# A change to a kernel

A Trainium2 kernel in raw Bass. Each change is traced through the code before it is run; then its result is given, and at the end why.

## The inputs

From the reference program:

~~~python
D_MODEL = 1024
BATCH = 1
SEQ = 256
DEPTH = 2
HEAD_DIM = 64
EPS = 1e-6
MLA_HEADS = 8
MLA_NOPE = 64
MLA_ROPE = 32
MLA_V = 64
Q_LORA = 384
KV_LORA = 256
ROPE_THETA = 10000.0
Q_BLOCK = 128
DIL_HEADS = 8
DIL_PATTERNS = ((128, 1), (512, 4), (2048, 16))
DIL_BLOCK = max(w // d for (w, d) in DIL_PATTERNS)
MOBA_HEADS = 16
MOBA_BLOCK = 256
MOBA_TOPK = 3
MOBA_QCHUNK = 16
D_FF = 4 * D_MODEL
PLE_DIM = 256
N_EVEN = (DEPTH + 1) // 2
N_ODD = DEPTH // 2
EVEN_IN = Q_LORA + KV_LORA + MLA_ROPE + 3 * DIL_HEADS * HEAD_DIM
EVEN_MIX = MLA_HEADS * MLA_V + DIL_HEADS * HEAD_DIM
ODD_MIX = MOBA_HEADS * HEAD_DIM
GRID_W = 64
CTX_LEN = 256
CONV_W = 1024
CONV_K = 3
N_HEADS = 8
N_KV_HEADS = 2
HEAD_DIM_2 = 128
GROUP = N_HEADS // N_KV_HEADS
ROPE_AXIS_DIM = HEAD_DIM_2 // 2
ROPE_PAIRS = ROPE_AXIS_DIM // 2
ATTN_SCALE = HEAD_DIM_2 ** -0.5
GLA_HEADS = 4
GLA_DK = D_MODEL // 2
GLA_DV = D_MODEL
GLA_DKH = GLA_DK // GLA_HEADS
GLA_DVH = GLA_DV // GLA_HEADS
GLA_RANK = 16
def setup_inputs(seed=0):
    out = dict(first_inputs(seed))
    for name, value in second_inputs(seed + 1).items():
        if name != "x":
            out[name + "_2"] = value
    return out
def setup_inputs(seed=0):
    import zlib
    import numpy as np
    out = dict(_drawn_inputs(seed))
    spreads = {}
    factors = {'e_cq_norm': 8.0,
     'e_ckv_norm': 5.026,
     'e_qn_nope': 8.0,
     'e_qn_rope': 8.0,
     'e_kn_nope': 8.0,
     'e_kn_rope': 8.0,
     'e_dil_qn': 5.114,
     'e_dil_kn': 5.759,
     'o_qn': 7.651,
     'o_kn': 5.922,
     'ple_norm': 6.004,
     'g_pre_2': 3.747,
     'g_post_2': 7.265,
     'q_norm_g_2': 200.0,
     'k_norm_g_2': 200.0,
     'b_decay_fwd_2': 64.0,
     'b_decay_bwd_2': 64.0,
     'gla_norm_g_2': 200.0,
     'b_gate_2': 8.0}
    for name, (base, spread) in spreads.items():
        noise = np.random.default_rng([zlib.crc32(name.encode()), seed]).standard_normal(out[name].shape)
        drawn = base * np.exp(spread * noise) if base else spread * noise
        out[name] = jnp.asarray(drawn.astype(out[name].dtype))
    for name, factor in factors.items():
        out[name] = (out[name] * factor).astype(out[name].dtype)
    return out
~~~

## The kernel

This version passes the check below. Parts that the changes do not touch are left out, as marked.

~~~python
from contextlib import ExitStack
import concourse.bass as bass
from concourse import mybir
F32 = mybir.dt.float32
F32R = mybir.dt.float32r
I32 = mybir.dt.int32
ALU = mybir.AluOpType
ACT = mybir.ActivationFunctionType
AX = mybir.AxisListType.X
P = 128
D = 1024
KC = D // P
S = 256
NT = S // P
EPS = 1e-6
RSQRT_SEED = float(0x5F3759DF)
BLK = 512
# ... lines 18 to 21 left out
ADA_W = 3 * D // (2 * FF_STEPS)
# ... lines 23 to 25 left out
Q_LORA, KV_LORA, ROPE, NOPE, HD = 384, 256, 32, 64, 64
# ... lines 27 to 31 left out
MLA_D = NOPE + ROPE
# ... lines 33 to 37 left out
        self.base, self.i = {}, 0
    def now(self, sem):
        return self.base.get(sem.name, 0)
    def next(self, sem, n=1):
        self.base[sem.name] = self.base.get(sem.name, 0) + n
        return self.base[sem.name]
# ... lines 44 to 62 left out
    def std(w, row=lambda i: 0, col=lambda i: 0):
# ... lines 64 to 78 left out
    for layer in range(2):
# ... lines 80 to 96 left out
GH, GDK, GDV, RANK = 4, 128, 256, 16
# ... lines 98 to 105 left out
TT = TOK // P
LEVELS = [P >> (n + 1) for n in range(7)]
TILES = {0: [2, 3, 0, 1], 1: [3, 2, 1, 0]}
# ... lines 109 to 113 left out
def second_plan(io):
# ... lines 115 to 122 left out
    for layer in range(2):
        w, n = io["w_in_2"][layer], layer
        def gated(name, b, br):
            return (f"{name}{n}", 1, [std(w, C_MG + b * D + half * BLK) for half in range(2)] + [std(br, half * BLK) for half in range(2)])
# ... lines 127 to 140 left out
def mixer_kernel(nc, io, out):
    plan = weight_plan(io) + second_plan(io)
    quads = [(name, sizes(q)) for name, _, qs in plan for q in qs]
    with ExitStack() as ctx:
        def sb(name, shape, dt=F32):
            return ctx.enter_context(nc.sbuf_tensor(name, shape, dt))
        def sem(name):
            return ctx.enter_context(nc.semaphore(name))
# ... lines 149 to 151 left out
        ATH = sb("ATH", [P, KC, 2 * S], F32R)
        ATL = sb("ATL", [P, KC, 2 * S], F32R)
# ... lines 154 to 158 left out
        bank = [ctx.enter_context(nc.psum_tensor(f"bank{b}", [P, BLK], F32)) for b in range(8)]
# ... lines 160 to 163 left out
        ident = cst("ident")
# ... lines 165 to 176 left out
        QKT = view(2 * 2 * S).rearrange("p (b n) -> p b n", b=2)
# ... lines 178 to 216 left out
        SPARE = sb("SPARE", [P, BLK])
        MOD = sb("MOD", [P, 2, 3 * KC, 2])
# ... lines 219 to 224 left out
        cond_sig, ada_used, ada_acc, ada_sums = (sem(n) for n in ("cond_sig", "ada_used", "ada_acc", "ada_sums"))
# ... lines 226 to 231 left out
        bank_free = [sem(f"bank_free{b}") for b in range(8)]
# ... lines 233 to 243 left out
        gated = sem("gated")
        zeroed = sem("zeroed")
        stored = sem("stored")
        BTH = sb("BTH", [P, KC, TOK], F32R)
        BTL = sb("BTL", [P, KC, TOK], F32R)
        TABLES = [[SPACE[:, 0:2 * KEYS], ARENA[:, a:a + 2 * KEYS]] for a in (NT * EVEN_IN + 4 * NT * MLA_D, NT * 3 * ODD_W + 4 * NT * MLA_D)]
        EBL = sb("EBL", [P, 2, TT])
        TMPA = sb("TMPA", [P, 1])[:, :]
        one = cst("ones")[:, 0:1]
        def at(base, n, pattern=None, **kw):
# ... lines 254 to 259 left out
        GBC = at(14848, 2 * D, "p (v n) -> p v n", v=2)
# ... lines 261 to 274 left out
        STATE = at(16384, 6 * GDV, "p (d s v) -> p d s v", d=2, s=3)
# ... lines 276 to 286 left out
        G = [at(base, 4 * TOK, "p (c n) -> p c n", c=4) for base in (10240, 4096)]
# ... lines 288 to 316 left out
        ada_taken, x_ss, x_diag, x_turned, x_val, x_new = (sem(n) for n in ("ada_taken", "x_ss", "x_diag", "x_turned", "x_val", "x_new"))
        o_done, o_squared, g_bc, g_bcast = (sem(n) for n in ("o_done", "o_squared", "g_bc", "g_bcast"))
        sig_done, bt_ready, inputs_ready, z_read = sem("sig_done"), sem("bt_ready"), sem("inputs_ready"), sem("z_read")
        tri_in, tri_ready = sem("tri_in"), sem("tri_ready")
        g_pre, g_logs, g_la, g_qb, g_kc, g_diff, g_exp = (sem(n) for n in ("g_pre", "g_logs", "g_la", "g_qb", "g_kc", "g_diff", "g_exp"))
        g_keys, g_kturned, g_kready, g_pair, g_level = (sem(n) for n in ("g_keys", "g_kturned", "g_kready", "g_pair", "g_level"))
        g_min, g_abs, g_normed, piece_out, z_out = (sem(n) for n in ("g_min", "g_abs", "g_normed", "piece_out", "z_out"))
        g_outer, g_state, g_att, g_out, g_rows, g_turned = (sem(n) for n in ("g_outer", "g_state", "g_att", "g_out", "g_rows", "g_turned"))
# ... lines 325 to 330 stand in the diff
            T = Tally()
            def load_modulation(layer, i, k):
                row, column = k % SLOTS * 2 * P, i * 2 * ADA_W + k // SLOTS * ADA_W
                src = io["w_ada_2"][layer][row:row + 2 * P, bass.ds(column, ADA_W)].rearrange("(c p) n -> p c n", p=P)
                sp.wait_ge(ada_used, T.next(ada_used))
                sp.dma_start(ADA[k % ADA_BUFS].rearrange("p (c n) -> p c n", c=2), src).then_inc(ada_landed[k % ADA_BUFS], 16)
            def load_table(layer, i):
                at = (T_DIL, T_MOBA)[layer] + 2 * i * KEYS
                if i >= 2:
                    sp.wait_ge(max_ready, layer * 2 * HEADS_E + 2 * (i - 1))
                elif layer:
                    sp.wait_ge(ada_sums, 1)
                sp.dma_start(TABLES[layer][i % 2], io["tables"][:, at:at + 2 * KEYS]).then_inc(table_in[i % 2], 16)
            def load_quads(qs, i, modulation=None, tables={}):
                for n, quad in enumerate(qs):
                    for slot, (w, row, column, k, width) in enumerate(quad):
                        for table in tables.get(n * SLOTS + slot, ()):
                            load_table(*table)
                        src = w[bass.ds(row(i), k * P), bass.ds(column(i), width)].rearrange("(c p) n -> p c n", p=P)
                        sp.wait_ge(lo_split, T.next(lo_split))
                        sp.dma_start(RAW[:, slot, 0:k * width].rearrange("p (c n) -> p c n", c=k), src) \
                            .then_inc(raw_landed[slot], 16)
                        if modulation is not None and n * SLOTS + slot in ADA_AFTER:
                            load_modulation(modulation, i, ADA_AFTER.index(n * SLOTS + slot))
# ... lines 355 to 361 stand in the diff
                elif name == "ukv":
                    load_quads(qs, 0, tables={3: [(0, 1)]})
# ... lines 364 to 371 left out
                else:
                    modulation = int(name[-1]) if name in ("ff0", "ff1") else None
# ... lines 374 to 377 left out
            for t in range(NT):
                sp.wait_ge(out_rows, t + 1)
                sp.dma_start(out[0][t * P:(t + 1) * P, :], h[:, t, :]).then_inc(stored, 16)
            sp.wait_ge(stored, 16 * NT)
        @block.gpsimd
        def _(pool):
            T = Tally()
            nc.gpsimd.memset(ZERO[:, :], 0.0).then_inc(zeroed, 1)
            def gla(layer):
                tq = TOK if layer == 0 else S
                steps = 4 + (len(LEVELS) - 1) * (tq // S) + 1
                for i in range(GH):
# ... lines 390 to 392 left out
                    nc.gpsimd.tensor_tensor(K2X, k, k, ALU.add).then_inc(g_kc, 1)
# ... lines 394 to 397 left out
                    nc.gpsimd.tensor_tensor(P1[:, 1, :, 0:tq], P1[:, 1, :, 0:tq], q, ALU.mult).then_inc(g_qb, 1)
# ... lines 399 to 402 left out
        def _(act):
# ... lines 404 to 410 left out
            def hi_unit(slot, k, width):
                act.wait_ge(raw_landed[slot], T.next(raw_landed[slot], 16))
                n = k * width
                nc.scalar.activation(WHI[:, slot, 0:n], RAW[:, slot, 0:n], ACT.Copy).then_inc(hi_split, 1)
            order = [q for _, q in quads] + [None]
            def segment(name, groups, work=lambda j, base: None, after={}):
                at = [n for n, _ in quads].index(name)
                n, qs = next((n, qs) for s, n, qs in plan if s == name)
                own = [q for q in quads if q[0] == name]
                nothing = lambda base: None
                def step(i, j, nxt):
                    base = T.now(gemm_step)
                    after.get((i, j, -1), nothing)(base)
                    for slot, (k, width) in enumerate(nxt or []):
                        if slot == SLOTS - 1:
                            work(j, base)
                        act.wait_ge(gemm_step, base + (slot + 1) * groups[j])
                        hi_unit(slot, k, width)
                        after.get((i, j, slot), nothing)(base)
                    if nxt is None:
                        work(j, base)
                    T.next(gemm_step, SLOTS * groups[j])
                for i in range(n):
                    T.i = i
                    for j in range(len(own)):
                        step(i, j, order[at] if j + 1 == len(own) and i + 1 < n else order[at + j + 1])
            def chunks_out(src, dst, gains=None):
                act.wait_ge(turned, T.next(turned))
                if gains is None:
                    nc.scalar.activation(dst, src[:, :].rearrange("p (c n) -> p c n", c=2), ACT.Copy).then_inc(chunk_val, 1)
# ... lines 441 to 456 left out
            def heads(pairs):
                def operands(i):
                    d, kind = pairs[i]
                    for par in range(2) if d == MLA_D else (i % 2,):
                        act.wait_ge(qk_turned, T.next(qk_turned))
                        nc.scalar.activation(QKT[0:d, par, 0:S], bank[par][0:d, 0:S], ACT.Copy)
                        nc.scalar.activation(QKT[0:d, par, S:2 * S], bank[par][0:d, S:2 * S], ACT.Copy,
                                             scale=GQK[0:d, kind:kind + 1]).then_inc(qk_ready, 1)
# ... lines 465 to 467 left out
                nc.scalar.activation(PIN.rearrange("p t n -> p (t n)"), bank[7][:, :], ACT.Copy).then_inc(p_val, 1)
# ... lines 469 to 598 left out
            for layer in range(2):
# ... lines 600 to 639 left out
                def gla_pair(i, p, *which):
                    if p:
                        act.wait_ge(g_level, (layer * GH + i) * (1 + len(LEVELS)) + 2 * p + 1)
                    for t in which:
                        if t >= nq:
                            continue
                        act.wait_ge(g_diff, T.next(g_diff))
                        for l in range(2):
                            dst, src = P2[:, l, t, :, :].rearrange("p k n -> p (k n)"), bank[t % 2][:, l * 2 * P:(l + 1) * 2 * P]
                            half = LEVELS[2 * p + l]
                            last = nc.scalar.activation(dst.rearrange("p (m e x) -> p m e x", e=2, x=half),
                                                        src.rearrange("p (e m x) -> p m e x", e=2, x=half), ACT.Exp)
                        last.then_inc(g_exp, 1)
# ... lines 653 to 657 left out
                def taken(q, u):
# ... lines 659 to 666 left out
                    nc.scalar.activation(dst, src, ACT.Copy, scale=scale).then_inc(piece_out, 1)
# ... lines 668 to 716 left out
                def sigmoid_g(b, rooms=G):
                    def work(j, base):
                        if j == 1 and b == 2:
                            act.wait_ge(z_read, layer + 1)
                        if j < 2 and b == 1:
                            act.wait_ge(bt_ready, layer * 10 + 3 + j)
                        if j < 2:
                            for c in range(4):
                                act.wait_ge(gemm_step, base + 4 * (SLOTS - 1) + c + 1)
                                nc.scalar.activation(rooms[j][:, c, 0:tq], bank[c][:, 0:tq], ACT.Sigmoid,
                                                     bias=col("b_gate_2", (layer * 3 + b) * KC + j * 4 + c)).then_inc(bank_free[c], 1)
                        if j == 1 and b == 1 and layer == 0:
                            act.wait_ge(inputs_ready, 2)
                            load_decay(1)
                            act.dma_start(MASK, io["mask"]).then_inc(mask_in, 16)
                    return work
                segment(f"mgc{layer}", [4] * 4, sigmoid_g(2, GC))
                def square_heads(room, count, w):
                    def work(j, base):
                        block = j
                        for c in range(count):
                            act.wait_ge(gemm_step, base + count * (SLOTS - 1) + c + 1)
                            nc.scalar.activation(room[:, bass.ds(block * 4 * TOK + c * TOK, w)], bank[c][:, 0:w], ACT.Square).then_inc(a_sq, 1)
# ... lines 740 to 762 left out
                def gate_taken(u):
                    act.wait_ge(gemm_step, steps1 + u + 1)
                    nc.scalar.activation(ZA[u][:, 0:tq], bank[7][:, 0:tq], ACT.Copy).then_inc(z_out, 1)
# ... lines 766 to 778 left out
                segment(f"mgb{layer}", [4] * 4, sigmoid_g(1, GA))
                def conv_z(j, base):
# ... lines 781 to 797 stand in the diff
                        o_square(v, t, 1)
                    if layer == 0:
# ... lines 800 to 806 left out
                def out_work(j, base):
                    if j == 0:
                        for n in range(nq):
                            act.wait_ge(gemm_step, base + nq * (SLOTS - 1) + n + 1)
                            o_square(n // 2, n % 2, 0)
# ... lines 812 to 818 stand in the diff
        @block.vector
        def _(dve):
# ... lines 821 to 824 left out
            weights = iter([(slot, k * width) for _, n, qs in plan for _ in range(n) for q in qs for slot, (k, width) in enumerate(sizes(q))])
            def lo(count, between=lambda: None):
                for _ in range(count):
                    slot, n = next(weights, (None, 0))
                    if n:
                        dve.wait_ge(hi_split, T.next(hi_split))
                        V.tensor_tensor(WLO[:, slot, 0:n], RAW[:, slot, 0:n], WHI[:, slot, 0:n], ALU.subtract).then_inc(lo_split, 1)
                    between()
# ... lines 833 to 858 left out
            def rows_out(dst, base, units, banks, width=BLK, scaled_by=None, squared=False):
                for t in range(NT):
# ... lines 861 to 868 left out
                    last.then_inc(bank_free[banks + t], 1)
                    T.next(bank_free[banks + t])
            def add_rows(base, units, cols, banks):
                for t in range(NT):
                    block_done(base, 0, units, t)
                    last = V.tensor_tensor(h[:, t, cols], h[:, t, cols], bank[banks + t][:, :], ALU.add)
                    last.then_inc(bank_free[banks + t], 1)
# ... lines 876 to 1159 left out
            for layer in range(2):
# ... lines 1161 to 1178 left out
                def modulation(i, k, c):
                    if c == 0:
                        dve.wait_ge(ada_landed[k % ADA_BUFS], T.next(ada_landed[k % ADA_BUFS], 16))
                    n = 2 * (k % SLOTS) + c
                    w = ADA[k % ADA_BUFS][:, c * ADA_W:(c + 1) * ADA_W]
                    for v in range(2):
                        a, s = ACC[v][:, bass.ds(i * 2 * ADA_W + k // SLOTS * ADA_W, ADA_W)], CTMP[:, 2 * n + v:2 * n + v + 1]
                        last = V.tensor_scalar(a, w, s, None, ALU.mult) if n == 0 else \
                            V.scalar_tensor_tensor(a, w, s, a, ALU.mult, ALU.add)
                    if c:
                        last.then_inc(ada_used, 1)
                    drain()
# ... lines 1191 to 1242 left out
                dve.wait_ge(ada_sums, T.next(ada_sums))
# ... lines 1244 to 1246 left out
                V.tensor_tensor(MOD[:, layer, late:3 * KC, :], bank[0][:, 0:2 * MOD_STEP].rearrange("p (c v) -> p c v", v=2),
                                b_ada[:, late:3 * KC, :].to_broadcast([P, MOD_STEP, 2]), ALU.add).then_inc(bank_free[0], 1)
# ... lines 1249 to 1258 left out
                for b in range(2):
# ... lines 1260 to 1268 left out
                    for t in range(NT):
                        n = 2 * (1 - b) + t
                        dve.wait_ge(bank_free[n], T.next(bank_free[n]) + 1)
# ... lines 1272 to 1297 left out
            def freed(ins, c):
                ins.then_inc(bank_free[c], 1)
                T.next(bank_free[c])
            for layer in range(2):
                tq = TOK if layer == 0 else S
                nq = tq // P
                sides = ((0, slice(0, S)), (1, slice(S, TOK)))
# ... lines 1305 to 1323 left out
                orders = [TILES[d] for d in range(2)]
# ... lines 1325 to 1361 left out
                def gla_place(m):
                    drain()
                    dve.wait_ge(g_level, T.next(g_level))
                    V.memset(TMPA, 0.0)
                    mask = MASK[:, m * P:(m + 1) * P].rearrange("p (o n) -> p o n", o=1).to_broadcast([P, nq, P])
# ... lines 1367 to 1382 stand in the diff
                    last.then_inc(g_state, 1)
                def gla_squares():
                    dve.wait_ge(g_out, T.next(g_out))
                    o = [bank[6 + t // 2][:, t % 2 * GDV:(t % 2 + 1) * GDV] for t in range(nq)]
# ... lines 1387 to 1396 left out
                def gla_rows():
                    o = [bank[6 + t // 2][:, t % 2 * GDV:(t % 2 + 1) * GDV] for t in range(nq)]
                    for t in range(nq):
                        last = V.tensor_scalar(ON[:, t, :], o[t], GR[:, t:t + 1], None, ALU.mult)
                    last.then_inc(g_rows, 1)
                def gla_gains(i):
                    for c in range(2):
                        dve.wait_ge(g_turned, T.next(g_turned))
                        last = V.tensor_scalar(VG[:, 0:nq, bass.ds(i * GDV + c * P, P)], bank[6 + c][:, 0:tq].rearrange("p (t n) -> p t n", t=nq),
                                               col("gla_norm_g_2", layer * 2 + c), None, ALU.mult)
                    last.then_inc(g_normed, 1)
                    drain()
                gla_min(6)
# ... lines 1410 to 1421 stand in the diff
                    gla_place(2)
                    gla_level(2, i)
# ... lines 1424 to 1446 left out
                gla_place(2)
                gla_level(2, GH - 1)
# ... lines 1449 to 1455 stand in the diff
                gla_place(5)
# ... lines 1457 to 1462 stand in the diff
                lo(1)
                gla_gains(GH - 1)
# ... lines 1465 to 1499 left out
                def gated(first, then=lambda n: None, rooms=G, gate=None):
                    def branch(n, c):
                        dve.wait_ge(bank_free[c], T.now(bank_free[c]) + 1)
                        y, o, g = Y[:, n * 4 + c, 0:tq], bank[c][:, 0:tq], rooms[n][:, c, 0:tq]
                        if first:
                            freed(V.tensor_tensor(y, g, o, ALU.mult), c)
                        else:
                            freed(V.tensor_tensor(WG[:, 0:tq], g, o, ALU.mult), c)
                            drain()
                            V.tensor_tensor(y, y, WG[:, 0:tq], ALU.add)
                            drain()
                    for n in range(2):
                        for c in range(4):
                            T.next(bank_free[c])
                        T.next(gemm_step, 4 * SLOTS)
                        if gate:
                            gate(n)
                        else:
                            lo(SLOTS)
                    for n in range(2):
                        groups(n, branch)
                        then(n)
                    drain()
# ... lines 1523 to 1528 left out
                def rotate(r):
# ... lines 1530 to 1533 left out
                    V.tensor_tensor(QS[:, r, 0:S], QS[:, r, 0:S], ROTW[:, r, :], ALU.add).then_inc(a_q, 1)
# ... lines 1535 to 1584 left out
                for c in range(TT):
                    dve.wait_ge(gemm_step, base + TT * (SLOTS - 1) + c + 1)
# ... lines 1587 to 1656 left out
                def weigh(v, t, half):
                    dve.wait_ge(o_squared, T.next(o_squared))
                    n, at = 4 * half + 2 * v + t, slice(half * BLK, (half + 1) * BLK)
                    V.tensor_tensor(OTMP[v][:, t, at], bank[n][:, :], GBC[:, v, at], ALU.mult).then_inc(bank_free[n], 1)
                    T.next(bank_free[n])
                def post(v):
                    V.tensor_tensor(OS, OSS[:, v, :, 0], OSS[:, v, :, 1], ALU.add)
                    drain()
                    V.tensor_scalar(OS, OS, EPS, None, ALU.add)
                    drain()
                    rsqrt(ORS, OS, nt1[:, 0:NT])
                    for t in range(NT):
                        V.scalar_tensor_tensor(rows[v][:, t, :], OTMP[v][:, t, :], ORS[:, t:t + 1], rows[v][:, t, :], ALU.mult, ALU.add) \
# ... lines 1670 to 1675 stand in the diff
                    weigh(1, 0, 1)
                    weigh(1, 1, 1)
# ... lines 1678 to 1696 left out
        def _(pe):
            T = Tally()
            mm, turn = nc.tensor.matmul, nc.tensor.transpose
# ... lines 1700 to 1705 left out
            def unit(slot, ready=None):
                pe.wait_ge(lo_split, T.next(lo_split) + SLOTS)
                if ready is not None:
                    pe.wait_ge(*ready)
            def rows_unit(slot, k, width, b0, c0, first, last, a, tok, acc, ready):
                unit(slot, ready)
                for t in range(NT):
                    if first and not acc:
                        pe.wait_ge(bank_free[b0 + t], T.next(bank_free[b0 + t]))
# ... lines 1715 to 1720 left out
            def rows_block(units, width, b0, chunk0=0, tok=0, ready=None, acc=False, a=(ATH, ATL), after={}):
                c0 = chunk0
                for u, (slot, k) in enumerate(units):
                    rows_unit(slot, k, width, b0, c0, u == 0, u == len(units) - 1, a, tok, acc, ready and ready[u])
                    c0 += k
                    if u in after:
                        after[u]()
# ... lines 1728 to 1735 left out
            def cols_block(ready=None, tok=0, width=S, after={}):
                for slot in range(SLOTS):
                    unit(slot, ready and ready[slot])
                    for j in range(BLK // P):
                        if slot == 0:
                            pe.wait_ge(bank_free[j], T.next(bank_free[j]))
# ... lines 1742 to 1749 left out
            std_units = [(s, 2) for s in range(SLOTS)]
# ... lines 1751 to 1769 left out
            def heads(pairs, stages, order):
                def operands(i):
                    room = stages[i % 2]
# ... lines 1773 to 1787 left out
                ready = next_ready()
                ready = [ready[1], ready[1], ready[2], ready[3]]
                for par in range(2):
                    pe.wait_ge(bank_free[par], T.now(bank_free[par]) + 1)
# ... lines 1792 to 1798 left out
                for par in range(2, 4):
                    pe.wait_ge(bank_free[par], T.now(bank_free[par]) + 1)
                for i in range(n + 1):
                    if i == n:
                        T.next(max_ready, 2)
                    if i < n:
                        apart = pairs[i][0] == MLA_D
                        for par in range(2):
# ... lines 1807 to 1810 left out
                            room = QKT[0:MLA_D, par, :] if apart else QKT[par * HD:(par + 1) * HD, i % 2, :]
                            q, k = room[:, 0:S], room[:, S:2 * S]
                            mm(bank[2 + par][:, 0:P], q[:, 0:P], k[:, 0:P], start=True, stop=True)
                            mm(bank[2 + par][:, P:KEYS], q[:, P:S], k, start=True, stop=True).then_inc(scored, 1)
# ... lines 1815 to 1824 left out
                    if i > 0:
# ... lines 1826 to 1828 left out
                        for par in range(2):
# ... lines 1830 to 1835 left out
                            mm(o[:, HD:2 * HD], p[:, 2 * P:KEYS], value(1, e + par), start=False, stop=True).then_inc(head_out, 1)
# ... lines 1837 to 1842 left out
            ready = next_ready()
# ... lines 1844 to 1847 left out
            for layer in range(2):
                if layer == 0:
# ... lines 1850 to 1854 left out
                    ready = next_ready()
# ... lines 1856 to 1864 left out
                    ready, turn_last = heads(dil + mla, [STAGE0, STAGE1[0]], (2, 3, 0, 1))
                else:
# ... lines 1867 to 1870 left out
                    ready, turn_last = heads(moba, [STAGE0, STAGE1[1]], (0, 1, 2, 3))
# ... lines 1872 to 1883 left out
                for i in range(FF_STEPS):
# ... lines 1885 to 1890 left out
                    for j in range(2):
                        ending = i == FF_STEPS - 1
                        if ending and j == 1:
                            ready = next_ready()
                        rows_block(std_units, BLK, 4 + 2 * j, tok=S, ready=hidden, acc=True, after={1: turn_first} if ending and j else {})
                        if ending:
                            for b in range(4 + 2 * j, 6 + 2 * j):
                                mm(bank[b][:, :], ZERO[0:1, 0:P], ZERO[0:1, :], start=False, stop=True, skip_group_check=True) \
                                    .then_inc(acc_open, 1)
                def modulation(v):
                    for n in range(MOD_STEP):
                        at = ((FF_STEPS - 1) * MOD_STEP + n) * P
                        last = mm(bank[0][:, 2 * n + v:2 * n + v + 1], ACC[v][:, at:at + P], cst("ones")[:, 0:1], start=True, stop=True)
                    return last
# ... lines 1905 to 1915 stand in the diff
                        if b < 4:
                            pe.wait_ge(bank_free[b], T.now(bank_free[b]) + 1)
                    for g in range(KC // 2):
                        for c in range(2 * g, 2 * g + 2):
                            for t in range(NT):
                                o = (c % 2) * S + t * P
                                last = mm(bank[XBANKS[v][g]][:, o:o + P], rows[v][:, t, c * P:(c + 1) * P], DIAGX[:, v, t, :], start=True, stop=True)
                        last.then_inc(x_turned, 1)
# ... lines 1924 to 1930 stand in the diff
            def cols_product(groups, rhs, width, b0=0, ready=None, wcols=BLK, after={}):
                rh, rl = rhs
                for slot in range(SLOTS):
                    unit(slot, ready and ready[slot])
                    for j in range(groups):
                        if slot == 0:
                            pe.wait_ge(bank_free[j], T.next(bank_free[j]))
                        for c in range(2):
                            w = slice(c * wcols + j * P, c * wcols + (j + 1) * P)
                            last = product(bank[j][:, 0:width], WHI[:, slot, w], WLO[:, slot, w], rh[:, 2 * slot + c, 0:width],
                                           rl[:, 2 * slot + c, 0:width], slot == 0 and c == 0, slot == SLOTS - 1 and c == 1)
                        last.then_inc(gemm_step, 1)
                    after.get(slot, lambda: None)()
            def rows_product(width, ready=None, after={}):
                for slot in range(SLOTS):
                    unit(slot, ready and ready[slot])
                    for t in range(TT):
                        if slot == 0:
                            pe.wait_ge(bank_free[t], T.next(bank_free[t]))
# ... lines 1950 to 1959 left out
            def keys_product(context, latent):
                pe.wait_ge(x_val, T.next(x_val, KC) - KC // 2)
                for slot in range(SLOTS):
                    unit(slot, context[slot])
                    for j, b in enumerate(XBANKS[1]):
                        if slot == 0:
                            pe.wait_ge(bank_free[b], T.next(bank_free[b]))
# ... lines 1967 to 1971 left out
                for slot in range(SLOTS):
                    pe.wait_ge(*latent[slot])
                    for j, b in enumerate(XBANKS[1]):
                        for c in range(2):
                            w = slice(c * BLK + j * P, c * BLK + (j + 1) * P)
# ... lines 1977 to 1991 stand in the diff
                    for t in range(nq):
                        if slot == 0:
                            pe.wait_ge(bank_free[t], T.next(bank_free[t]))
                        for c in range(2):
                            w, tk = slice(c * BLK, (c + 1) * BLK), slice(t * P, (t + 1) * P)
# ... lines 1997 to 2004 stand in the diff
                    for slot in range(SLOTS):
                        if t == tiles[0]:
# ... lines 2007 to 2016 left out
            for layer in range(2):
                tq = TOK if layer == 0 else S
                nq = tq // P
                AT, BT = (ATH, ATL), (BTH, BTL)
# ... lines 2021 to 2072 left out
                def gla_pair(i, p, *which):
                    for t in which:
                        if t >= nq:
                            continue
                        exps_done(i, 4 + p * nq + t - 1)
                        for d in range(2):
                            at0 = TRI_LEVEL + (2 * p + d) * 2 * P
                            columns = TRI[:, at0:at0 + 2 * P].rearrange("p (l k n) -> p l k n", l=2, k=2)
                            whole, first, apart = bank[t % 2][:, :], P // 2 * (1 - d), P // 2 * (1 + 2 * d)
                            o = bass.AP(whole.tensor, whole.offset + first, [list(whole.ap[0]), [2 * P, 2], [apart, 2], [1, P // 2]])
                            last = gla_sums(i, o, d, t, columns)
                        last.then_inc(g_diff, 1)
# ... lines 2085 to 2109 left out
                def gla_turn():
                    pe.wait_ge(g_keys, T.next(g_keys))
                    for d in range(2):
                        for t in range(TT):
                            last = turn(bank[4 + d][:, t * P:(t + 1) * P], P1[:, 0, d, t * P:(t + 1) * P], ident)
                    last.then_inc(g_kturned, 1)
                o = [bank[6 + t // 2][:, t % 2 * GDV:(t % 2 + 1) * GDV] for t in range(nq)]
                def values(i):
                    return [VG[:, t, bass.ds(i * GDV, GDV)] for t in range(TT)]
                def gla_outer(i):
# ... lines 2120 to 2130 stand in the diff
                        pe.wait_ge(g_normed, T.next(g_normed))
                    opened = set()
                    for n in range(1, TT):
                        pe.wait_ge(g_state, T.next(g_state))
                        for d in range(2):
                            t = TILES[d][n]
# ... lines 2137 to 2145 left out
                def gla_rows():
                    pe.wait_ge(g_rows, T.next(g_rows))
                    for c in range(2):
                        for t in range(nq):
                            last = turn(bank[6 + c][:, t * P:(t + 1) * P], ON[:, t, c * P:(c + 1) * P], ident)
                        last.then_inc(g_turned, 1)
                for b in (2, 3):
                    pe.wait_ge(bank_free[b], T.now(bank_free[b]) + 1)
# ... lines 2154 to 2164 left out
                gla_pair(0, 0, 0, 1)
                gla_turn()
                gla_pair(0, 0, 2, 3)
                columns(0, 3, 0)
# ... lines 2169 to 2177 stand in the diff
                    gla_scores(2, i)
                    pe.wait_ge(g_min, 2 * (layer * GH + i + 2))
                    pe.wait_ge(g_abs, 2 * (layer * GH + i + 2))
                    columns(i + 1, 0, 0)
                    gla_pair(i, 1, 2, 3)
# ... lines 2183 to 2200 left out
                    gla_pair(i + 1, 0, 2, 3)
                    value_tile(i + 1, 3)
                    gla_rows()
                    columns(i + 1, 3, 0)
# ... lines 2205 to 2213 stand in the diff
                gla_pair(i, 1, 2, 3)
                columns(GH, 0, 1)
                gla_scores(3, i)
                gla_pair(i, 2, 0, 1)
# ... lines 2218 to 2225 left out
                gla_scores(7, i)
                columns(GH, 2, 1)
# ... lines 2228 to 2246 stand in the diff
                    mm(o, cst("rot"), q, start=True, stop=True).then_inc(a_rot, 1)
                def key_sums():
                    pe.wait_ge(a_sq, T.next(a_sq, AKV))
                    for n in range(AKV * TT):
                        last = mm(bank[4][:, AH * nq + n:AH * nq + n + 1], SQK[:, n * P:(n + 1) * P], one_col, start=True, stop=True)
# ... lines 2252 to 2336 left out
                gate_unit(7, 1)
                gated(branch_ready())
# ... lines 2339 to 2345 stand in the diff
                    turn_x(1)
INV_TURN = float(1.0 / (2.0 * 3.141592653589793))
# ... lines 2348 to 2383 left out
    half = ROPE // 2
# ... lines 2385 to 2439 left out
~~~

## The check

Each version is built for the chip and then run in the instruction-level simulator with its race detector on. The run must end, and the outputs must be finite and agree with the reference within bounds. A version can fail by a data race, a semaphore race, a deadlock, NaN or inf, wrong values, a read of memory that it has not written, or a refusal by the build. The simulator fills memory that was never written with NaN and refuses most reads of bytes that still belong to an earlier tile. The race detector takes semaphore waits and drains, with what follows from them, as order. Queue order serves between TensorE's matmuls and transposes, except in the row-tile case below; on another engine it does not order a compute instruction's write after an earlier compute instruction's read, whatever the distance. It also counts as data races, when nothing orders them, two engines on one PSUM bank and 32-partition quadrant, reads included; two matmuls from different row tiles of one tiling mode into one bank and quadrant; and two Pool instructions in which different Q7 cores both read or both write the same 16 partitions, the cores being counted from each operand's start partition. A wait on an engine's compute instruction covers its earlier compute instructions. Most reads of SBUF or PSUM bytes last written under another tensor's name are refused, padding included.

## Change 1, to the kernel above

~~~diff
--- before.py
+++ after.py
@@ -325,6 +325,9 @@
         a_sq, a_sums, a_stored, a_diag, a_bc, a_gain, a_rot, a_q, a_score = (sem(n) for n in ("a_sq", "a_sums", "a_stored", "a_diag", "a_bc", "a_gain", "a_rot", "a_q", "a_score"))
         a_max, a_exp, a_norm, a_turned, a_pt, a_out = (sem(n) for n in ("a_max", "a_exp", "a_norm", "a_turned", "a_pt", "a_out"))
         out_rows = sem("out_rows")
+        g_short, g_rows_out, g_rows_in = sem("g_short"), sem("g_rows_out"), sem("g_rows_in")
+        GROWS = SPARE[0:2 * KC, 0:P]
+        gate_store = nc.dram_tensor("gate_store", (2, KC, 2, P), F32, kind="Internal").ap()
         block = ctx.enter_context(nc.Block())
         @block.sync
         def _(sp):
@@ -355,7 +358,17 @@
             for half in range(2):
                 columns = slice(half * BLK, (half + 1) * BLK)
                 sp.dma_start(h[:, :, columns], io["x"][0][:, columns].rearrange("(t p) n -> p t n", p=P)).then_inc(x_in[half], 16)
+            def load_gate_rows(layer, sides):
+                sp.wait_ge(g_bc, layer + 1)
+                sp.dma_start(gate_store[layer].rearrange("c v n -> (c v) n"), GROWS).then_inc(g_rows_out, 16)
+                sp.wait_ge(bt_ready, layer * 10 + 6)
+                sp.wait_ge(g_rows_out, 16 * (layer + 1))
+                for v in range(sides):
+                    row = gate_store[layer][:, v, :].rearrange("(o c) n -> o c n", o=1).to_broadcast([P, KC, P])
+                    sp.dma_start(GBC[:, v, :].rearrange("p (c n) -> p c n", c=KC), row).then_inc(g_rows_in, 16)
             for name, n, qs in plan:
+                if name in ("out0", "out1"):
+                    load_gate_rows(int(name[-1]), 2 - int(name[-1]))
                 if name == "uq":
                     sp.dma_start(CAUSAL, io["tables"][:, T_CAUSAL:T_CAUSAL + KEYS]).then_inc(causal_in, 16)
                     load_quads(qs, 0, tables={3: [(0, 0)]})
@@ -781,17 +794,16 @@
                     if j == 3:
                         sigmoid_z(SIGC, 1)(j, base)
                 segment(f"conv{layer}", [4] * 4, conv_z)
-                segment(f"mga{layer}", [4] * 4, sigmoid_g(0))
+                def gate_rows(base):
+                    act.wait_ge(g_short, layer + 1)
+                    nc.scalar.activation(GROWS, bank[4][0:2 * KC, 0:P], ACT.Copy).then_inc(g_bc, 1)
+                segment(f"mga{layer}", [4] * 4, sigmoid_g(0), {(0, 0, 1): gate_rows})
                 tiles = [(1, 0), (1, 1), (0, 0), (0, 1)][4 - nq:]
                 def o_square(v, t, half):
                     if half:
                         act.drain()
                     nc.scalar.activation(JUNK[:, v, t * BLK:(t + 1) * BLK], bank[4 * half + 2 * v + t][:, :], ACT.Square, scale=D ** -0.5,
                                          accum_out=OSS[:, v, t, half:half + 1]).then_inc(o_squared, 1)
-                def gate_rows(base):
-                    for b in range(nq):
-                        act.wait_ge(g_bc, T.next(g_bc))
-                        nc.scalar.activation(GBC[:, b // 2, b % 2 * BLK:(b % 2 + 1) * BLK], bank[4 + b][:, :], ACT.Copy).then_inc(bank_free[4 + b], 1)
                 def early_tiles(base):
                     for v, t in tiles[:-1]:
                         act.wait_ge(o_done, T.next(o_done))
@@ -812,7 +824,7 @@
                     else:
                         act.wait_ge(gemm_step, base + SLOTS)
                         o_square(0, 1, 1)
-                segment(f"out{layer}", [nq, 1], out_work, {(0, 0, 0): gate_rows, (0, 1, -1): early_tiles})
+                segment(f"out{layer}", [nq, 1], out_work, {(0, 1, -1): early_tiles})
                 if layer == 0:
                     x_affine(1, 1)
                     new_squares(0)
@@ -1367,16 +1379,16 @@
                     V.copy_predicated(ATT[:, 0:tq].rearrange("p (t n) -> p t n", t=nq), mask,
                                       bank[4 + m % 2][:, 0:tq].rearrange("p (t n) -> p t n", t=nq)).then_inc(g_att, 1)
                 def gla_states():
+                    dve.wait_ge(g_outer, T.next(g_outer))
+                    V.tensor_copy(STATE[:, :, 0, :], bank[4][:, :].rearrange("p (d v) -> p d v", d=2)).then_inc(g_state, 1)
+                    drain()
                     dve.wait_ge(g_qb, T.next(g_qb))
                     dve.wait_ge(g_outer, T.next(g_outer))
-                    for d in range(2):
-                        last = V.tensor_copy(STATE[:, d, 0, :], bank[4 + d][:, 0:GDV])
+                    for d, o in enumerate(orders):
+                        last = V.scalar_tensor_tensor(STATE[:, d, 1, :], STATE[:, d, 0, :], EBL[:, d, o[1]:o[1] + 1], bank[5][:, d * GDV:(d + 1) * GDV], ALU.mult, ALU.add)
                     last.then_inc(g_state, 1)
                     drain()
-                    for d, o in enumerate(orders):
-                        last = V.scalar_tensor_tensor(STATE[:, d, 1, :], STATE[:, d, 0, :], EBL[:, d, o[1]:o[1] + 1], bank[4 + d][:, GDV:2 * GDV], ALU.mult, ALU.add)
-                    last.then_inc(g_state, 1)
-                    drain()
+                    dve.wait_ge(g_outer, T.next(g_outer))
                     for d, o in enumerate(orders):
                         last = V.scalar_tensor_tensor(STATE[:, d, 2, :], STATE[:, d, 1, :], EBL[:, d, o[2]:o[2] + 1],
                                                       bank[2][:, d * GDV:(d + 1) * GDV], ALU.mult, ALU.add)
@@ -1410,12 +1422,11 @@
                 lo(1)
                 gla_decays(0)
                 gla_keys(0)
-                lo(2)
                 gla_level(0, 0)
                 gla_level(1, 0)
                 for i in range(GH - 1):
                     gla_states()
-                    lo(1)
+                    lo(1 if i else 3)
                     gla_place(0)
                     gla_min()
                     gla_place(1)
@@ -1449,7 +1460,6 @@
                 gla_level(3, GH - 1)
                 gla_place(3)
                 gla_place(4)
-                lo(1)
                 gla_level(4, GH - 1)
                 gla_level(5, GH - 1)
                 lo(1)
@@ -1457,6 +1467,7 @@
                 gla_place(6)
                 gla_level(6, GH - 1)
                 gla_place(7)
+                lo(1)
                 gla_squares()
                 gla_roots()
                 gla_rows()
@@ -1670,6 +1681,7 @@
                             .then_inc(out_rows if layer else x_new, 1)
                 lo(SLOTS)
                 T.next(gemm_step, nq * SLOTS + SLOTS)
+                dve.wait_ge(g_rows_in, 16 * (2 if layer == 0 else 3))
                 for n in range(nq):
                     weigh(n // 2, n % 2, 0)
                 if layer == 0:
@@ -1905,11 +1917,13 @@
                 p_split = (p_ready, T.next(p_ready))
                 rows_block([(0, 1), (1, 1)], BLK, 0, ready=[p_split] * 2, a=(BTH, BTL))
                 turn_second()
-                rows_block([(2, 1), (3, 1)], BLK, 2, a=(BTH, BTL))
-                pe.wait_ge(ada_acc, T.next(ada_acc))
-                pe.wait_ge(bank_free[0], T.next(bank_free[0]))
-                modulation(0).then_inc(ada_taken, 1)
-                modulation(1).then_inc(ada_sums, 1)
+                def modulation_first():
+                    pe.wait_ge(ada_acc, T.next(ada_acc))
+                    pe.wait_ge(bank_free[0], T.next(bank_free[0]))
+                    modulation(0).then_inc(ada_taken, 1)
+                def modulation_second():
+                    modulation(1).then_inc(ada_sums, 1)
+                rows_block([(2, 1), (3, 1)], BLK, 2, a=(BTH, BTL), after={0: modulation_first})
                 def turn_x(v):
                     pe.wait_ge(x_diag, T.next(x_diag))
                     for b in XBANKS[v]:
@@ -1924,7 +1938,7 @@
                 def turn_context():
                     pe.wait_ge(chunk_val, T.now(turned))
                     turn_x(1)
-                rows_block(std_units, BLK, 2, ready=ready)
+                rows_block(std_units, BLK, 2, ready=ready, after={0: modulation_second})
                 if layer == 0:
                     ready = next_ready()
                 rows_block(std_units, BLK, 0, after={0: turn_context} if layer else {2: turn_first})
@@ -1977,15 +1991,8 @@
                             last = product(bank[b][:, 0:S], WHI[:, slot, w], WLO[:, slot, w], ATH[:, 2 * slot + c, 0:S], ATL[:, 2 * slot + c, 0:S],
                                            slot == 0 and c == 0, slot == SLOTS - 1 and c == 1)
                         last.then_inc(gemm_step, 1)
-            def gate_rows(layer, sides):
-                for v in range(sides):
-                    for half in range(2):
-                        b = 4 + 2 * v + half
-                        pe.wait_ge(bank_free[b], T.next(bank_free[b]))
-                        for c in range(4):
-                            column = MOD[:, layer, 2 * KC + 4 * half + c, v:v + 1]
-                            last = mm(bank[b][:, c * P:(c + 1) * P], column.to_broadcast([P, P]), ident, start=True, stop=True)
-                        last.then_inc(g_bc, 1)
+            def gate_rows(layer):
+                mm(bank[4][0:2 * KC, 0:P], MOD[:, layer, 2 * KC:3 * KC, :].rearrange("p c v -> p (c v)"), ident, start=True, stop=True).then_inc(g_short, 1)
             def out_products(layer, nq, ready):
                 for slot in range(SLOTS):
                     unit(slot, ready[slot])
@@ -1997,8 +2004,6 @@
                             last = product(bank[t][:, :], ATH[:, 2 * slot + c, tk], ATL[:, 2 * slot + c, tk], WHI[:, slot, w], WLO[:, slot, w],
                                            slot == 0 and c == 0, slot == SLOTS - 1 and c == 1)
                         last.then_inc(gemm_step, 1)
-                    if slot == 0:
-                        gate_rows(layer, nq // NT)
                 tiles = [2, 3, 0, 1][4 - nq:]
                 for t in tiles:
                     pe.wait_ge(bank_free[4 + t], T.next(bank_free[4 + t]))
@@ -2120,11 +2125,11 @@
                     v = values(i)
                     pe.wait_ge(g_kready, T.next(g_kready))
                     pe.wait_ge(*outside(i, 2))
-                    for d in range(2):
-                        for n, room in enumerate((bank[4 + d][:, 0:GDV], bank[4 + d][:, GDV:2 * GDV], bank[2][:, d * GDV:(d + 1) * GDV])):
-                            t = TILES[d][n]
+                    for n in range(TT - 1):
+                        for d in range(2):
+                            t, room = TILES[d][n], bank[(4, 5, 2)[n]][:, d * GDV:(d + 1) * GDV]
                             last = mm(room, P1[:, 0, d, t * P:(t + 1) * P], v[t], start=True, stop=True)
-                    last.then_inc(g_outer, 1)
+                        last.then_inc(g_outer, 1)
                 def gla_inter(i):
                     pe.wait_ge(g_qb, T.next(g_qb))
                     if i:
@@ -2169,9 +2174,12 @@
                 for i in range(GH - 1):
                     gla_outer(i)
                     columns(i, 3, 1)
+                    if layer:
+                        gla_pair(i, 1, 0, 1)
                     gla_inter(i)
                     gla_scores(0, i)
-                    gla_pair(i, 1, 0, 1)
+                    if layer == 0:
+                        gla_pair(i, 1, 0, 1)
                     pe.wait_ge(*outside(i, 3))
                     gla_pre(i + 1)
                     gla_scores(1, i)
@@ -2205,9 +2213,12 @@
                 i = GH - 1
                 gla_outer(i)
                 columns(i, 3, 1)
+                if layer:
+                    gla_pair(i, 1, 0, 1)
                 gla_inter(i)
                 gla_scores(0, i)
-                gla_pair(i, 1, 0, 1)
+                if layer == 0:
+                    gla_pair(i, 1, 0, 1)
                 gla_scores(1, i)
                 gla_scores(2, i)
                 columns(GH, 0, 0)
@@ -2228,19 +2239,18 @@
                 gla_values(i)
                 columns(GH, 3, 0)
                 columns(GH, 3, 1)
-                gla_rows()
                 T.next(g_normed)
                 pe.wait_ge(*outside(GH, 3))
                 def branch_ready():
                     first = T.next(bt_ready)
                     second = T.next(bt_ready)
                     return [(bt_ready, first)] * 2 + [(bt_ready, second)] * 2
-                def gated(b):
+                def gated(b, after={}):
                     for n in range(2):
-                        cols_product(4, AT, tq)
+                        cols_product(4, AT, tq, after={} if n else after)
                     for n in range(2):
                         cols_product(4, BT, tq, ready=b)
-                gated(branch_ready())
+                gated(branch_ready(), {0: gla_rows})
                 one_col = cst("ones")[:, 0:1]
                 def rotated(o, q):
                     pe.wait_ge(a_gain, T.next(a_gain))
@@ -2339,7 +2349,7 @@
                 for _ in range(2):
                     for _ in range(4):
                         cols_product(4, AT, tq)
-                gated(branch_ready())
+                gated(branch_ready(), {0: lambda: gate_rows(layer)})
                 ready = [(bt_ready, T.next(bt_ready)) for s in range(SLOTS)]
                 out_products(layer, nq, ready)
                 if layer == 0:
~~~

### Trace

1. Hunks in order.
- H1: new semaphores `g_short`, `g_rows_out`, `g_rows_in`; `GROWS = SPARE[0:16, 0:128]`; DRAM tensor `gate_store` (2, 8, 2, 128).
- H2: SP `load_gate_rows` stores `GROWS` to `gate_store[layer]`, then loads `GBC` by broadcast, ahead of segments `out0`/`out1`.
- H3: ACT `gate_rows` copies `bank[4][0:16, 0:128]` to `GROWS` at `(0, 0, 1)` of `mga`; the old four-bank `gate_rows` goes.
- H4: the `out` segment loses its `(0, 0, 0)` hook.
- H5: DVE `gla_states` takes three `g_outer` waits; new layout in banks 4, 5, 2.
- H6 to H8: `lo` calls move later.
- H9: DVE waits on `g_rows_in` before `weigh`.
- H10, H11: PE `modulation(0)` and `modulation(1)` move into `after` hooks; bank 0.
- H12, H13: PE `gate_rows` becomes one matmul into bank 4; the call in `out_products` goes.
- H14: `gla_outer` runs tile-outer, three `g_outer` increments.
- H15, H16: `gla_pair(i, 1, 0, 1)` moves ahead of `gla_inter` in layer 1.
- H17: the last `gla_rows` moves into the first `gated`.
- H18: `gate_rows(layer)` hooked into the `mga` `gated`.

2. Removed blocks and `bank_free[4..7]`. Old PE `gate_rows` did `pe.wait_ge(bank_free[b], T.next(bank_free[b]))` for b = 4 + 2v + half, and old ACT `gate_rows` incremented `bank_free[4 + b]`. One tally step and one increment per bank leave together: banks 4 to 7 in layer 0, banks 4 and 5 in layer 1. `out_products` now waits `T.next(bank_free[4 + t])`, met by the same earlier increment as the old block's wait. DVE `weigh` has no `bank_free` wait for these banks. Whether DVE or ACT tallies the removed increment elsewhere is left out. PE's counts balance.

3. New PE `gate_rows`. `lhsT` is `MOD[:, layer, 16:24, :]` as [128, 16], contiguous since v is innermost; `rhs` is `ident` [128, 128]; the output is [16, 128] fp32 from partition 0 with `start=True`. Row c·2+v holds the gate for feature c·128+n. The store view `(c v) n` has the same order, and the load gives `GBC[p, v, c·128+n]`, as before. Is bank 4 free? There is no `bank_free[4]` wait. The matmul follows slot 0 of the first `cols_product` of `mga`, behind `unit`'s `lo_split` waits, so DVE readers earlier than those `lo` calls are covered. The attention readers of bank 4 lie three segments back and are ordered through `branch_ready()` of `mgb`. The `conv` section on PE writes banks 0 to 3 through `cols_product`; its readers' lines are left out. Nothing printed reads bank 4 there.

4. ACT copy. `act.wait_ge(g_short, layer + 1)` precedes it: 1 in layer 0, 2 in layer 1. The hook runs after `hi_unit(1)` of step (0, 0), and PE needs only slot 0, split in the previous step, so no cycle arises. The next write of bank 4 is in `out_products`, behind `unit` waits that follow later `hi_split` increments; a wait on a later ACT instruction covers the copy. Layer 1's overwrite of `GROWS` follows `g_rows_out` 16 → SP load → `g_rows_in` 32 → DVE → PE → `g_short` 2. Other users of `SPARE` during `mga` are left out, so a clash there can be neither shown nor excluded.

5. SP chain. `g_bc` now gets one increment per layer, matching `layer + 1`. `sp.wait_ge(g_rows_out, 16 * (layer + 1))` supplies the completion wait that the Trainium skill, "DMA: Bandwidth & Descriptors", requires between a writing and a reading DMA. `g_rows_in`: two DMAs reach 32 in layer 0, one more reaches 48, and DVE waits 32 then 48. Both are full totals, and the third DMA is issued long after the first wait. The source repeats by step 0 and the destination names each element once; all is fp32, so HWDGE needs no cast.

6. `bt_ready, layer * 10 + 6`. The `mgb` sigmoid waits `layer * 10 + 3 + j`. With two per branch, values 5 and 6 are the `branch_ready()` of `mga`, and 7 to 10 the four `ready` entries, giving 10 per layer. `GBC` spans 14848 to 16895 and `STATE` starts at 16384, so they overlap; `STATE` is dead after the GLA phase, which precedes value 6. `G` ends at 10240 + 4·512 = 12288, taking TOK as 512. Does SP stall what DVE needs? SP arrives here after issuing all of `mga`; value 6 comes before the BT products and needs no `out` weights. Later tenants of those bytes are left out.

7. GLA states, one head. PE writes n=0 to bank 4 (d=0 tile 2, d=1 tile 3), n=1 to bank 5, n=2 to bank 2, each [128, 256] halves. Both matmuls of a bank are single groups with `start=True`, so clearing bits harms nothing. DVE reads bank 4 after the first `g_outer`, bank 5 after the second, bank 2 after the third, while PE writes other banks. `g_state` still rises three times. The first increment now precedes DVE's `g_qb` wait, but `gla_inter` has its own. `EBL` is read after that wait. The next bank 4 or 5 write, `gla_scores(0, i)`, follows the three `g_state` waits of `gla_inter`.

8. `lo` totals. Prologue 3 → 1, loop heads 3 → 5; tail one removed, one added. The sum is unchanged. The two delayed splits follow `gla_states` of head 0, and `gla_outer(0)` follows `columns(0, 3, 0)`. A cycle needs that call to wait on a delayed split. `unit` waits `T.next + SLOTS`, and the stock of splits depends on `columns`, left out. In the tail, the moved `lo` follows `gla_place(7)`; `gla_scores(7, i)` precedes `columns(GH, 2, 1)`. Neither closes fully on printed lines.

9. `gla_pair(i, 1, 0, 1)` early, layer 1. It writes banks 0 and 1, guarded by `exps_done(i, 5)` and `exps_done(i, 6)` for nq = 2, which travel with it. Those exps belong to pair 0 and need no state. ACT's `g_level` wait still guards `P2`. Layer 0 keeps its order.

10. Last `gla_rows`. It waits `g_rows` and writes banks 6 and 7, while `cols_product` uses 0 to 3. Slot 0 of that product needs a split made before DVE's `gla_gains`, which waits `g_turned`. The tail holds `lo(1)` before `gla_squares` and `lo(1)` before `gla_gains`; whether these reach slot 0 depends on the left-out tally.

11. Modulation. `modulation_first` keeps both waits; the surrounding blocks write banks 2 and 3. `modulation(1)` writes odd columns of bank 0 later. DVE reads bank 0 only after `ada_sums`. A reader of bank 0 on `ada_taken` would collide, but the old code issued both back to back, so such a reader would already have overlapped. A cycle arises if the splits for the next slot 0 follow the `ada_sums` wait; those splits are left out. The following bank 0 block waits `bank_free[0]`, raised by the `MOD` add.

12. Weighing. No fault is shown by printed lines. Open points are the split timing of steps 8, 10 and 11 (deadlock) and the aliasing of `SPARE` and `GBC` (race). The riskiest new access is the DMA into `GBC`, closed by `sp.wait_ge(bt_ready, layer * 10 + 6)` before it and the `g_rows_in` wait after it. The forecast is a pass.

Verdict before the run: it passes the check (chance of passing: 62 in 100).

### Result

The version passed the check. It also gave the right result on a Trainium2 chip.

## Why change 1 passed

A near version failed with a data race:

~~~text
PsumBankConflict: PSUM bank conflict (core 0): DVE READ(bank4) and the earlier PE WRITE(bank4) both use PSUM bank 4, partitions 0-31, and nothing orders them: the earlier instruction is PE instruction #4349 and engine DVE is only synchronized with PE instructions through #4348.
Prior Instruction I-14751 :  PE Matmult out=[dt.float32@bank4_set+256:[[512, 128], [1, 256]]] in=[dt.float32@ARENA_set+3072:[[19456, 128], [1, 256]], dt.float32@ARENA_set+12672:[[19456, 128], [1, 128]]] start_tensor_calc=True stop_tensor_calc=True tile_size=(128, 128) tile_position=(0, 0) 
[cut]
~~~

From that version to this one:

~~~diff
--- before.py
+++ after.py
@@ -1381,12 +1381,10 @@
                 def gla_states():
                     dve.wait_ge(g_outer, T.next(g_outer))
-                    for d in range(2):
-                        last = V.tensor_copy(STATE[:, d, 0, :], bank[4 + d][:, 0:GDV])
-                    last.then_inc(g_state, 1)
+                    V.tensor_copy(STATE[:, :, 0, :], bank[4][:, :].rearrange("p (d v) -> p d v", d=2)).then_inc(g_state, 1)
                     drain()
                     dve.wait_ge(g_qb, T.next(g_qb))
                     dve.wait_ge(g_outer, T.next(g_outer))
                     for d, o in enumerate(orders):
-                        last = V.scalar_tensor_tensor(STATE[:, d, 1, :], STATE[:, d, 0, :], EBL[:, d, o[1]:o[1] + 1], bank[4 + d][:, GDV:2 * GDV], ALU.mult, ALU.add)
+                        last = V.scalar_tensor_tensor(STATE[:, d, 1, :], STATE[:, d, 0, :], EBL[:, d, o[1]:o[1] + 1], bank[5][:, d * GDV:(d + 1) * GDV], ALU.mult, ALU.add)
                     last.then_inc(g_state, 1)
                     drain()
@@ -2130,5 +2128,5 @@
                     for n in range(TT - 1):
                         for d in range(2):
-                            t, room = TILES[d][n], (bank[4 + d][:, 0:GDV], bank[4 + d][:, GDV:2 * GDV], bank[2][:, d * GDV:(d + 1) * GDV])[n]
+                            t, room = TILES[d][n], bank[(4, 5, 2)[n]][:, d * GDV:(d + 1) * GDV]
                             last = mm(room, P1[:, 0, d, t * P:(t + 1) * P], v[t], start=True, stop=True)
                         last.then_inc(g_outer, 1)
~~~

The exposed place is `gla_states` against `gla_outer`. The change moves `last.then_inc(g_outer, 1)` inside the `n` loop, so DVE reads group n=0 while PE still issues n=1 and n=2. The deciding rule is in the Trainium skill, "PSUM — Partial Sum Buffer": two engines on one bank and quadrant collide even at disjoint columns, so PSUM must be guarded by bank, not by address. The check counts the same thing as a race.

The line that keeps it right is `bank[(4, 5, 2)[n]][:, d * GDV:(d + 1) * GDV]`. Each n owns a whole bank, and each read follows its own `dve.wait_ge(g_outer, T.next(g_outer))`.

The near version kept the old rooms: n=0 in `bank[4 + d][:, 0:GDV]` and n=1 in `bank[4 + d][:, GDV:2 * GDV]`. The message names a PE write at `bank4_set+256`, 256 columns wide, which fits n=1, d=0. DVE is synchronized through #4348, the matmul just before it, which in that loop is the second n=0 matmul and carries the first `g_outer` increment. The only read of bank 4 between the first and second `g_outer` waits is the copy of `bank[4][:, 0:GDV]`, and it meets #4349 in bank 4.

In the original kernel those same rooms were safe because one `g_outer` increment followed all six matmuls. The near version on a chip: not run.

The trace in hindsight. The forecast was right. Step 7 decided it: each of banks 4, 5 and 2 is read after its own `g_outer` wait while PE writes another bank. Step 12 named the DMA into `GBC` as the riskiest access, whereas the near version's run points to the GLA bank layout.

Steps 2, 3, 4, 6, 8, 10 and 11 rested partly on left-out lines. Step 6 inferred the `bt_ready` numbering and TOK as 512, and step 9 did not see `exps_done`. The result settles the deadlock doubts of steps 8, 10 and 11 for this run, and the race detector reported no clash on `SPARE` or `GBC`.

To carry over. When one completion increment after a run of matmuls is split into several, list for each increment the PSUM banks that the reader then touches and the banks that the remaining matmuls still write. Where nothing else orders them, the two sets must share no bank and quadrant; disjoint columns of one bank are not enough.
